# A change to a kernel

A Trainium2 kernel in Tile. Each change is traced through the code before it is run; then its result is given, and at the end why.

## The inputs

From the reference program:

~~~python
D_MODEL = 1024
BATCH = 1
SEQ = 512
DEPTH = 1
HEAD_DIM = 64
SB_HEADS = 8
DIL_PAIRS = ((128, 1), (512, 4), (2048, 16))
DIL_HEADS_PER_GROUP = 4
DIL_HEADS = DIL_HEADS_PER_GROUP * len(DIL_PAIRS)
SB_WIDTH = SB_HEADS * HEAD_DIM
DIL_WIDTH = DIL_HEADS * HEAD_DIM
DIL_OUT_WIDTH = DIL_HEADS_PER_GROUP * HEAD_DIM
IN_WIDTH = 3 * SB_WIDTH + 3 * DIL_WIDTH + 2 * D_MODEL
D_FF = ((8 * D_MODEL + 3 * 256 - 1) // (3 * 256)) * 256
Q_BLOCK = 128
RMS_EPS = 1e-6
ALIBI_MAX_BIAS = 8.0
SPLITS = tuple(int(c) for c in np.cumsum([SB_WIDTH, SB_WIDTH, SB_WIDTH, DIL_WIDTH, DIL_WIDTH, DIL_WIDTH, D_MODEL]))
kernel_name = "hybrid_stickbreak_dilated_gated"
_drawn_inputs = setup_inputs
def setup_inputs(seed: int = 0) -> dict:
    key = jax.random.key(seed)
    ks = jax.random.split(key, 11)
    f32 = jnp.float32
    def nrm(k, shape, fan_in):
        return jax.random.normal(k, shape, f32) * (fan_in ** -0.5)
    return {
        "x": jax.random.normal(ks[0], (BATCH, SEQ, D_MODEL), f32),
        "norm_mix_g": 1.0 + 0.01 * jax.random.normal(ks[1], (DEPTH, D_MODEL), f32),
        "w_in": nrm(ks[2], (DEPTH, D_MODEL, IN_WIDTH), D_MODEL),
        "w_sb_up": nrm(ks[3], (DEPTH, SB_WIDTH, D_MODEL), SB_WIDTH),
        "w_dil_up": nrm(ks[4], (DEPTH, DIL_OUT_WIDTH, D_MODEL), DIL_OUT_WIDTH),
        "w_out": nrm(ks[5], (DEPTH, D_MODEL, D_MODEL), D_MODEL),
        "norm_ffn_g": 1.0 + 0.01 * jax.random.normal(ks[6], (DEPTH, D_MODEL), f32),
        "w_ffn_in": nrm(ks[7], (DEPTH, D_MODEL, 2 * D_FF), D_MODEL),
        "w_ffn_out": nrm(ks[8], (DEPTH, D_FF, D_MODEL), D_FF),
        "norm_final_g": 1.0 + 0.01 * jax.random.normal(ks[9], (D_MODEL,), f32),
    }
def setup_inputs(seed=0):
    import zlib
    import numpy as np
    out = dict(_drawn_inputs(seed))
    spreads = {}
    factors = {'norm_mix_g': 8.0, 'norm_ffn_g': 7.821, 'norm_final_g': 5.701}
    for name, (base, spread) in spreads.items():
        noise = np.random.default_rng([zlib.crc32(name.encode()), seed]).standard_normal(out[name].shape)
        drawn = base * np.exp(spread * noise) if base else spread * noise
        out[name] = __import__('jax').numpy.asarray(drawn.astype(out[name].dtype))
    for name, factor in factors.items():
        out[name] = (out[name] * factor).astype(out[name].dtype)
    return out
~~~

## The kernel

This version passes the check below.

~~~python
import math
from contextlib import ExitStack, nullcontext
import concourse.bass as bass
import concourse.bass_isa as bass_isa
import concourse.tile as tile
from concourse import mybir
from concourse._compat import with_exitstack
from concourse.masks import make_identity
F32 = mybir.dt.float32
F32R = mybir.dt.float32r
BF16 = mybir.dt.bfloat16
AF = mybir.ActivationFunctionType
ALU = mybir.AluOpType
P = 128
S = 512
D = 1024
KD = D // P
DFF = 2816
KF = DFF // P
EPS = 1e-6
NEG = -(2.0 ** 100)
NOSYNC = mybir.DependencyInfo(mybir.DependencyClass.NoSync, mybir.DependencyReason.SCHED_ONLY)
BANKS = {"proj": 2, "att": 5, "o": 1}
RAW, NT, NR, NQ, NS = 3, 10, 9, 16, 10
@with_exitstack
def trunk_kernel(ctx, tc, xT, gains, w_in, w_up, w_o, w_f, w_d, bias, out):
    nc = tc.nc
    V, A, G, T = nc.vector, nc.scalar, nc.gpsimd, nc.tensor
    cp = ctx.enter_context(tc.tile_pool(name="cp", bufs=1))
    wp = ctx.enter_context(tc.tile_pool(name="wp", bufs=3))
    xp = ctx.enter_context(tc.tile_pool(name="xp", bufs=1))
    pp = ctx.enter_context(tc.tile_pool(name="pp", bufs=2, space=bass.MemoryType.PSUM))
    def bank(tag, name):
        return pp.tile([P, S], F32, tag=tag, name=name, bufs=BANKS[tag])
    warm = cp.tile([P, P], BF16)
    V.memset(warm, 0.0)
    pw = bank("o", "warm")
    for _ in range(9):
        T.matmul(pw, warm, warm.unsqueeze(1).to_broadcast([P, 4, P]), start=True, stop=True)
    A.preload_act_table_set("natural_log_exp_and_others")
    chunks = []
    def add_chunks(ap, n, per):
        for i in range(n):
            chunks.append((ap[i], per))
    add_chunks(w_in, 46, 1024)
    add_chunks(w_up, 8, 768)
    add_chunks(w_o, 8, 1024)
    add_chunks(w_f, 44, 1024)
    for f in range(KD):
        for o, n in ((0, 1024), (1024, 1024), (2048, 768)):
            chunks.append((w_d[f][:, o:o + n], n))
    raws, parts = {}, {}
    state = {"dma": 0, "split": 0}
    def dma_chunk(i):
        ap, n = chunks[i]
        r = wp.tile([P, 1024], F32, tag="raw", name=f"raw{i}", bufs=RAW)
        nc.sync.dma_start(out=r[:, :n], in_=ap)
        raws[i] = r
    def split_chunk(i):
        n = chunks[i][1]
        r = raws.pop(i)
        hi = wp.tile([P, 1024], F32R, tag="whi", name=f"whi{i}")
        lo = wp.tile([P, 1024], F32R, tag="wlo", name=f"wlo{i}")
        A.copy(hi[:, :n], r[:, :n])
        V.tensor_tensor(out=lo[:, :n], in0=r[:, :n], in1=hi[:, :n].bitcast(F32), op=ALU.subtract)
        parts[i] = (hi, lo)
    def weights(i, ahead=2):
        with tc.high_priority() if i > 4 else nullcontext():
            while state["split"] <= min(i + ahead, len(chunks) - 1):
                j = state["split"]
                while state["dma"] <= min(j + 2, len(chunks) - 1):
                    dma_chunk(state["dma"])
                    state["dma"] += 1
                split_chunk(j)
                state["split"] += 1
        return parts[i]
    def mm3(ps, shi, slo, mhi, mlo, first, last):
        T.matmul(ps, shi, mhi, start=first, stop=False)
        T.matmul(ps, shi, mlo, start=False, stop=False)
        T.matmul(ps, slo, mhi, start=False, stop=last)
    def split_to(hi, lo, src):
        A.copy(hi, src)
        V.tensor_tensor(out=lo, in0=src, in1=hi.bitcast(F32), op=ALU.subtract)
    xs, xh, xl = [], [], []
    sqp = ctx.enter_context(tc.tile_pool(name="sqp", bufs=2))
    gt = cp.tile([P, 24], F32)
    nc.gpsimd.dma_start(out=gt, in_=gains)
    def norm_split(k, x, gcol, hi, lo):
        g = gt[:, gcol + k:gcol + k + 1]
        i = A.mul(hi, x, g)
        V.scalar_tensor_tensor(out=lo, in0=x, scalar=g, in1=hi.bitcast(F32), op0=ALU.mult, op1=ALU.subtract)
        return i
    def norm_square(k, x, acc, name, after=None):
        sq = acc if k == 0 else sqp.tile([P, S], F32, tag="sq", name=f"sq{name}_{k}")
        i = A.activation(sq, x, AF.Square)
        if after is not None:
            tc.add_manual_dep(i.ins, after.ins.name, NOSYNC, reason="issue order")
        if k:
            G.tensor_tensor(out=acc, in0=acc, in1=sq, op=ALU.add)
    attp = tc.tile_pool(name="attp", bufs=1)
    ap_ = attp.__enter__()
    acc1 = cp.tile([P, S], F32, tag="acc", name="acc1")
    for i in range(2):
        raws[i] = wp.tile([P, 1024], F32, tag="raw", name=f"raw{i}", bufs=RAW)
        parts[i] = tuple(wp.tile([P, 1024], F32R, tag=f"w{t}", name=f"w{t}{i}") for t in ("hi", "lo"))
    state.update(dma=2, split=2)
    for k in range(KD):
        if k % 2 == 0:
            cs = slice(k * P, (k + 2) * P)
            for i in range(2):
                nc.sync.dma_start(out=raws[i][:, cs], in_=w_in[i][:, cs])
                if i == 0:
                    x = ap_.tile([P, S], F32, tag="t", name=f"x{k}", bufs=NT)
                    nc.sync.dma_start(out=x, in_=xT[k])
                    xs.append(x)
        else:
            x = ap_.tile([P, S], F32, tag="t", name=f"x{k}", bufs=NT)
            nc.sync.dma_start(out=x, in_=xT[k])
            xs.append(x)
    for k in range(KD):
        cs = slice(k * P, (k + 2) * P)
        if k % 2 == 0:
            split_to(parts[0][0][:, cs], parts[0][1][:, cs], raws[0][:, cs])
        hi = xp.tile([P, S], F32R, tag=f"xh{k}", name=f"xh{k}")
        lo = xp.tile([P, S], F32R, tag=f"xl{k}", name=f"xl{k}")
        last_split = norm_split(k, xs[k], 0, hi, lo)
        if k % 2 == 0:
            split_to(parts[1][0][:, cs], parts[1][1][:, cs], raws[1][:, cs])
        xh.append(hi)
        xl.append(lo)
    for k in range(KD):
        norm_square(k, xs[k], acc1, "1", last_split)
    ident = cp.tile([P, P], F32)
    make_identity(nc, ident)
    idb = cp.tile([P, P], BF16)
    V.tensor_copy(idb, ident)
    ones = cp.tile([P, P], F32)
    G.memset(ones, 1.0)
    mh = cp.tile([P, 8], F32)
    G.memset(mh, -0.5)
    tri0 = ap_.tile([P, S], F32, tag="t", name="tri0", bufs=NT)[:, :P]
    G.memset(tri0, -1.0)
    G.affine_select(out=tri0, in_=tri0, pattern=[[-1, P]], compare_op=ALU.is_ge, fill=0.0, base=0, channel_multiplier=1)
    tri = cp.tile([P, P], F32R)
    V.tensor_copy(tri, tri0)
    mask0 = ap_.tile([P, S], F32, tag="t", name="mask0", bufs=NT)[:, :2 * P].rearrange("p (a b) -> p a b", a=2)
    G.memset(mask0, NEG)
    G.affine_select(out=mask0, in_=mask0, pattern=[[0, 2], [-1, P]], compare_op=ALU.is_ge, fill=0.0, base=0, channel_multiplier=1)
    mask = cp.tile([P, 2, P], BF16)
    V.tensor_copy(mask, mask0)
    def blk(t, kind, c):
        if kind == 0:
            return t[:, c * P:(c + 1) * P]
        return t.rearrange("p (i c) -> p c i", c=4)[:, c, :]
    def row_factors(acc, sq, n, name):
        ps = bank("o" if name in "12" else "att", f"ss{name}")
        for t in (acc, sq):
            for j in range(n if t is not None else 0):
                T.matmul(ps[:, j:j + 1], blk(t, j // 4, j % 4), ones[:, 0:1], start=t is acc and j == 0,
                         stop=t is sq or sq is None, skip_group_check=True)
        ms = cp.tile([P, 8], F32, tag="ms", name=f"ms{name}")
        i = V.tensor_scalar(out=ms[:, :n], in0=ps[:, :n], scalar1=1.0 / D, scalar2=EPS, op0=ALU.mult, op1=ALU.add)
        r = cp.tile([P, 8], F32, tag="r", name=f"r{name}")
        G.tensor_tensor(out=r[:, :n], in0=ms[:, :n], in1=mh[:, :n], op=ALU.pow)
        return r, i
    def broadcast_rows(r, c0, n, name):
        dg = sqp.tile([P, S], F32, tag="sq", name=f"dg{name}")
        for c in range(n):
            d = dg[:, c * P:(c + 1) * P]
            if c % 2:
                A.mul(d, ident, r[:, c:c + 1])
            else:
                V.tensor_scalar_mul(d, ident, r[:, c:c + 1])
        ps = bank("o" if name in "12" else "att", f"rb{name}")
        T.matmul(ps[:, :n * P], ones, dg[:, :n * P], start=True, stop=True)
        return ps
    with tc.high_priority():
        r1, _ = row_factors(acc1, None, 8, "1")
        rbp = broadcast_rows(r1, 0, 4, "1")
        rb = cp.tile([P, S], F32, tag="rb", name="rb1")
        V.tensor_copy(rb, rbp)
    ci = [0]
    def next_weights(ahead=2):
        w = weights(ci[0], ahead)
        ci[0] += 1
        return w
    def product(ps, mh_, ml_, w, nk, first=True, last=True, k0=0):
        hi, lo = w
        for k in range(nk):
            cs = slice(k * P, (k + 1) * P)
            mm3(ps, hi[:, cs], lo[:, cs], mh_[k0 + k], ml_[k0 + k], first and k == 0, last and k == nk - 1)
    def proj_feature(name, scale=None, ps=None):
        if ps is None:
            ps = bank("proj", f"pj{name}")
            product(ps, xh, xl, next_weights(), KD)
        o = ap_.tile([P, S], F32, tag="qk", name=name, bufs=NQ)
        with tc.high_priority():
            if scale is None:
                V.tensor_tensor(out=o, in0=ps, in1=rb, op=ALU.mult)
            else:
                V.scalar_tensor_tensor(out=o, in0=ps, scalar=scale, in1=rb, op0=ALU.mult, op1=ALU.mult)
        return o
    def proj_token(name, kind, wide):
        v = ap_.tile([P, 4, wide], F32, tag=name, name=name)
        nk = 1024 // wide
        if wide == 512:
            banks = [bank("att", f"pv{name}{c}") for c in range(4)]
            order = [(j, c) for j in range(KD // nk) for c in range(4)]
            w = {}
        else:
            w = {0: next_weights(), 1: next_weights(1)}
            order = [(j, c) for c in range(4) for j in range(KD // nk)]
            banks = {}
        for j, c in order:
            if j not in w:
                w[j] = next_weights()
            if c not in banks if wide != 512 else False:
                banks[c] = bank("proj", f"pv{name}{c}")
            ps = banks[c][:, :wide]
            whi, wlo = w[j]
            for i in range(nk):
                k = j * nk + i
                cs = slice(i * wide, (i + 1) * wide)
                mm3(ps, blk(xh[k], kind, c), blk(xl[k], kind, c), whi[:, cs], wlo[:, cs], k == 0, k == KD - 1)
            if j == KD // nk - 1:
                with tc.high_priority():
                    A.mul(v[:, c, :], ps, r1[:, 4 * kind + c:4 * kind + c + 1])
        return v
    def tt(name):
        return ap_.tile([P, S], F32, tag="t", name=name, bufs=NT)
    def rt(name):
        return ap_.tile([P, S], F32R, tag="rr", name=name, bufs=NR)
    def stack(name):
        return ap_.tile([P, S], F32R, tag="st", name=name, bufs=NS)
    o_hi, o_lo = [], []
    def split_out(name, src):
        if name[0] == "s":
            hi = ap_.tile([P, S], F32R, tag=f"oh{name}", name=f"oh{name}")
            lo = ap_.tile([P, S], F32R, tag=f"ol{name}", name=f"ol{name}")
        else:
            hi, lo = stack(f"oh{name}"), stack(f"ol{name}")
        split_to(hi, lo, src)
        o_hi.append(hi)
        o_lo.append(lo)
    def sb_pair(n, q, k, v, hb):
        hs = [slice(0, 64), slice(64, 128)]
        ks, qa, qb = [], [], []
        for h in range(2):
            ks.append(stack(f"ks{n}{h}"))
            qa.append(stack(f"qa{n}{h}"))
            qb.append(stack(f"qb{n}{h}"))
            A.copy(ks[h][hs[0]], k[hs[h]])
            V.tensor_tensor(out=ks[h][hs[1]], in0=k[hs[h]], in1=ks[h][hs[0]].bitcast(F32), op=ALU.subtract)
            for r in hs:
                A.copy(qa[h][r], q[hs[h]])
                V.tensor_tensor(out=qb[h][r], in0=q[hs[h]], in1=qa[h][r].bitcast(F32), op=ALU.subtract)
        def score(ps, o, h, a, start):
            ps = ps[:, o:o + S - a * P]
            if a < 3:
                T.matmul(ps, ks[h][:, a * P:(a + 1) * P], qa[h][:, a * P:], start=start, stop=False, skip_group_check=True)
                T.matmul(ps, ks[h][:, a * P:(a + 1) * P], qb[h][:, a * P:], start=False, stop=False, skip_group_check=True)
            else:
                T.matmul(ps, k[hs[h], a * P:], q[hs[h], a * P:], start=start, stop=False, skip_group_check=True)
        def scores(name, parts, masked):
            ps = bank("att", f"z{n}{name}")
            for i, (h, a, o) in enumerate(parts):
                score(ps, o, h, a, i == 0)
            T.matmul(ps.rearrange("p (a b) -> p a b", b=P)[:, masked, :], idb, mask[:, :len(parts)], start=False, stop=False, skip_group_check=True)
            return ps
        def breaks(name, ps):
            t = tt(f"t{n}{name}")
            A.activation(t, ps, AF.Abs)
            A.activation(t, t, AF.Exp, scale=-1.0)
            A.activation(t, t, AF.Ln, bias=1.0)
            V.scalar_tensor_tensor(out=t, in0=ps, scalar=0.0, in1=t, op0=ALU.max, op1=ALU.add)
            hi, lo = rt(f"h{n}{name}"), rt(f"l{n}{name}")
            split_to(hi, lo, t)
            T.matmul(ps, tri, hi, start=False, stop=False, skip_group_check=True)
            T.matmul(ps, tri, lo, start=False, stop=True, skip_group_check=True)
            return ps, t
        def total(name, t):
            r = tt(f"r{n}{name}")
            G.partition_all_reduce(r, t, P, bass_isa.ReduceOp.add)
            return r
        def later(ps, t, cs, r):
            V.tensor_tensor(out=t[:, cs], in0=ps[:, cs], in1=r, op=ALU.subtract)
            A.activation(t[:, cs], t[:, cs], AF.Exp)
        def plain(ps, t, cols):
            v = lambda y: y.rearrange("p (a b) -> p a b", b=P)[:, cols, :]
            A.activation(v(t), v(ps), AF.Exp)
        z13 = [scores(f"x{h}", [(h, 1, 0), (h, 3, 384)], slice(0, 4, 3)) for h in range(2)]
        z2 = scores("y", [(0, 2, 0), (1, 2, 256)], slice(0, 4, 2))
        b13 = [breaks(f"x{h}", z13[h]) for h in range(2)]
        b2 = breaks("y", z2)
        r13 = [total(f"x{h}", b13[h][1]) for h in range(2)]
        r2 = total("y", b2[1])
        plain(*b2, slice(0, 4, 2))
        for h in range(2):
            o = 256 * h
            later(*b2, slice(o + 128, o + 256), r13[h][:, 384:512])
            G.tensor_tensor(out=r2[:, o + 128:o + 256], in0=r2[:, o + 128:o + 256], in1=r13[h][:, 384:512], op=ALU.add)
            plain(*b13[h], slice(0, 4, 3))
            later(*b13[h], slice(128, 384), r2[:, o:o + 256])
            G.tensor_tensor(out=r13[h][:, 128:384], in0=r13[h][:, 128:384], in1=r2[:, o:o + 256], op=ALU.add)
        z0 = [scores(f"z{h}", [(h, 0, 0)], slice(0, 1)) for h in range(2)]
        b0 = [breaks(f"z{h}", z0[h]) for h in range(2)]
        for h in range(2):
            plain(*b0[h], slice(0, 1))
            later(*b0[h], slice(128, 512), r13[h][:, 0:384])
        po = bank("o", f"o{n}")
        for a in range(4):
            for h in range(2):
                if a == 0:
                    m = b0[h][1]
                elif a == 1:
                    m = b13[h][1][:, 0:384]
                elif a == 2:
                    m = b2[1][:, 256 * h:256 * h + 256]
                else:
                    m = b13[h][1][:, 384:512]
                c = (hb + h) * 64
                T.matmul(po[hs[h], a * P:], v[:, a, c:c + 64], m, start=a == 0, stop=a == 3, skip_group_check=True)
        split_out(f"s{n}", po)
    def dil_pair(n, q, k, v):
        hs = [slice(0, 64), slice(64, 128)]
        ptiles = []
        for h in range(2):
            sl = 2 * n + h
            pr, tl = [], []
            for g in range(3):
                ps = bank("att", f"d{n}{h}{g}")
                for c in range(4):
                    T.matmul(blk(ps, g, c), blk(k[g][hs[h]], g, c), blk(q[g][hs[h]], g, c), start=True, stop=True)
                pr.append(ps)
            ps = bank("att", f"d{n}{h}3")
            for c in range(3):
                T.matmul(ps[:, (c + 1) * P:(c + 2) * P], blk(k[0][hs[h]], 0, c), blk(q[0][hs[h]], 0, c + 1), start=True, stop=True)
            pr.append(ps)
            for g in range(4):
                t = tt(f"p{n}{h}{g}")
                b = bt[:, sl, g, :]
                if g == 0:
                    vt = lambda y: y.rearrange("p (c i) -> p c i", c=4)
                    bb = b.unsqueeze(1).to_broadcast([P, 4, P])
                elif g < 3:
                    vt = lambda y: y.rearrange("p (i c) -> p i c", c=4)
                    bb = b.unsqueeze(2).to_broadcast([P, P, 4])
                else:
                    vt = lambda y: y[:, P:].rearrange("p (c i) -> p c i", c=3)
                    bb = b.unsqueeze(1).to_broadcast([P, 3, P])
                V.tensor_tensor(out=vt(t), in0=vt(pr[g]), in1=bb, op=ALU.add)
                tl.append(t)
            m = tt(f"m{n}{h}")
            V.tensor_tensor(out=m, in0=tl[0], in1=tl[1], op=ALU.max)
            V.tensor_tensor(out=m, in0=m, in1=tl[2], op=ALU.max)
            V.tensor_tensor(out=m[:, P:], in0=m[:, P:], in1=tl[3][:, P:], op=ALU.max)
            mb = tt(f"mb{n}{h}")
            G.partition_all_reduce(mb, m, P, bass_isa.ReduceOp.max)
            for g in range(4):
                s = slice(P if g == 3 else 0, S)
                V.tensor_tensor(out=tl[g][:, s], in0=tl[g][:, s], in1=mb[:, s], op=ALU.subtract)
                A.activation(tl[g][:, s], tl[g][:, s], AF.Exp)
            G.tensor_tensor(out=m, in0=tl[0], in1=tl[1], op=ALU.add)
            G.tensor_tensor(out=m, in0=m, in1=tl[2], op=ALU.add)
            G.tensor_tensor(out=m[:, P:], in0=m[:, P:], in1=tl[3][:, P:], op=ALU.add)
            ptiles.append((tl, m))
        pn = bank("o", f"n{n}")
        for g in range(3):
            for c in range(4):
                for h in range(2):
                    cl = (2 * n + h) * 64
                    T.matmul(blk(pn[hs[h]], g, c), v[g][:, c, cl:cl + 64], blk(ptiles[h][0][g], g, c),
                             start=g == 0 and c == 0, stop=False, skip_group_check=True)
        for c in range(3):
            for h in range(2):
                cl = (2 * n + h) * 64
                T.matmul(pn[hs[h], (c + 1) * P:(c + 2) * P], v[0][:, c, cl:cl + 64], ptiles[h][0][3][:, (c + 1) * P:(c + 2) * P],
                         start=False, stop=c == 2, skip_group_check=True)
        pl = bank("att", f"dl{n}")
        for h in range(2):
            T.matmul(pl[hs[h]], ones[:, :64], ptiles[h][1], start=True, stop=True)
        rl = tt(f"rl{n}")
        V.reciprocal(rl, pl)
        V.tensor_tensor(out=rl, in0=pn, in1=rl, op=ALU.mult)
        split_out(f"d{n}", rl)
    vs = None
    for n in range(4):
        first = [None, None]
        if n == 0:
            first = [bank("proj", f"first{i}") for i in range(2)]
            w = [next_weights(1 - i) for i in range(2)]
            for j in range(KD):
                for i in range(2):
                    cs = slice(j * P, (j + 1) * P)
                    mm3(first[i], w[i][0][:, cs], w[i][1][:, cs], xh[j], xl[j], j == 0, j == KD - 1)
        q = proj_feature(f"sq{n}", 0.125, first[0])
        k = proj_feature(f"sk{n}", None, first[1])
        if n == 0:
            vs = proj_token("vs", 0, 512)
        sb_pair(n, q, k, vs, 2 * n)
    bt = ap_.tile([P, 4, 512], F32, tag="vs", name="bt").rearrange("p a (b c) -> p a b c", b=4)
    nc.gpsimd.dma_start(out=bt.rearrange("p a b c -> p (a b c)"), in_=bias)
    qd, kd, vd = [], [], []
    for g in range(3):
        qd.append([proj_feature(f"dq{g}{i}", 0.125) for i in range(2)])
        kd.append([proj_feature(f"dk{g}{i}") for i in range(2)])
        if g == 0:
            vd.append(proj_token("vd0", 0, 256))
    v12 = proj_token("vd12", 1, 512)
    vd += [v12[:, :, 0:256], v12[:, :, 256:512]]
    for n in range(2):
        dil_pair(n, [t[n] for t in qd], [t[n] for t in kd], vd)
    gs, gd = [], []
    for f in range(KD):
        gs.append(proj_feature(f"gs{f}"))
        gd.append(proj_feature(f"gd{f}"))
    mhi, mlo = [], []
    for f in range(KD):
        whi, wlo = next_weights()
        p1 = bank("att", f"us{f}")
        product(p1, o_hi, o_lo, (whi, wlo), 4)
        p2 = bank("att", f"ud{f}")
        product(p2, o_hi, o_lo, (whi[:, 512:], wlo[:, 512:]), 2, k0=4)
        A.activation(gs[f], gs[f], AF.Sigmoid)
        A.activation(gd[f], gd[f], AF.Sigmoid)
        V.tensor_tensor(out=gs[f], in0=p1, in1=gs[f], op=ALU.mult)
        V.tensor_tensor(out=gd[f], in0=p2, in1=gd[f], op=ALU.mult)
        V.tensor_tensor(out=gs[f], in0=gs[f], in1=gd[f], op=ALU.add)
        hi = xp.tile([P, S], F32R, tag=f"xh{f}", name=f"mh{f}")
        lo = xp.tile([P, S], F32R, tag=f"xl{f}", name=f"ml{f}")
        split_to(hi, lo, gs[f])
        mhi.append(hi)
        mlo.append(lo)
    attp.__exit__(None, None, None)
    fp = ctx.enter_context(tc.tile_pool(name="fp", bufs=1))
    x2, uh, ul = [], [], []
    acc2 = cp.tile([P, S], F32, tag="acc", name="acc2")
    xall = fp.tile([P, KD, S], F32)
    for f in range(KD):
        x = xall[:, f, :]
        nc.gpsimd.dma_start(out=x, in_=xT[f])
        ps = bank("proj", f"po{f}")
        product(ps, mhi, mlo, next_weights(), KD)
        V.tensor_tensor(out=x, in0=ps, in1=x, op=ALU.add)
        hi = fp.tile([P, S], F32R, tag=f"uh{f}", name=f"uh{f}")
        lo = fp.tile([P, S], F32R, tag=f"ul{f}", name=f"ul{f}")
        norm_split(f, x, 8, hi, lo)
        norm_square(f, x, acc2, "2")
        x2.append(x)
        uh.append(hi)
        ul.append(lo)
    with tc.high_priority():
        r2, _ = row_factors(acc2, None, 4, "2")
        rbp2 = broadcast_rows(r2, 0, 4, "2")
        rb2 = cp.tile([P, S], F32, tag="rb", name="rb2")
        V.tensor_copy(rb2, rbp2)
    hh, hl = [], []
    for i in range(KF):
        pg = bank("att", f"pg{i}")
        product(pg, uh, ul, next_weights(), KD)
        pu = bank("att", f"pu{i}")
        product(pu, uh, ul, next_weights(), KD)
        a = fp.tile([P, S], F32, tag="fa", name=f"fa{i}", bufs=2)
        b = fp.tile([P, S], F32, tag="fb", name=f"fb{i}", bufs=2)
        V.tensor_tensor(out=a, in0=pg, in1=rb2, op=ALU.mult)
        A.activation(a, a, AF.Silu)
        V.tensor_tensor(out=b, in0=pu, in1=rb2, op=ALU.mult)
        V.tensor_tensor(out=a, in0=a, in1=b, op=ALU.mult)
        if i < KD:
            hi = xp.tile([P, S], F32R, tag=f"xh{i}", name=f"hh{i}")
            lo = xp.tile([P, S], F32R, tag=f"xl{i}", name=f"hl{i}")
        else:
            hi = fp.tile([P, S], F32R, tag=f"hh{i}", name=f"hh{i}")
            lo = fp.tile([P, S], F32R, tag=f"hl{i}", name=f"hl{i}")
        split_to(hi, lo, a)
        hh.append(hi)
        hl.append(lo)
    acc3 = cp.tile([P, S], F32, tag="acc", name="acc3")
    def finish_block(f, ps, cs):
        x = x2[f][:, cs]
        added = V.tensor_tensor(out=x, in0=ps[:, cs], in1=x, op=ALU.add)
        if f < KD - 1:
            sq = acc3 if f == 0 else sqp.tile([P, S], F32, tag="sq", name=f"sq3_{f}")
            A.activation(sq, x, AF.Square)
            if f:
                G.tensor_tensor(out=acc3, in0=acc3, in1=sq, op=ALU.add)
        else:
            A.activation(lsq[:, cs], x, AF.Square)
        A.mul(x, x, gt[:, 16 + f:17 + f])
        return added
    for f in range(KD - 1):
        ps = bank("proj", f"pd{f}")
        for j, nk in ((0, 8), (8, 8), (16, 6)):
            product(ps, hh, hl, next_weights(), nk, j == 0, j == 16, k0=j)
        finish_block(f, ps, slice(0, S))
    ws = [next_weights(2 - j) for j in range(3)]
    lsq = sqp.tile([P, S], F32, tag="sq", name="lsq")
    hs = S // 2
    def scale_rows(cs, rb3, rs3, parts, after=()):
        for i, (eng, f, n) in enumerate(parts):
            y = xall[:, f:f + n, cs]
            if eng is G:
                for j in range(n):
                    G.tensor_tensor(out=y[:, j], in0=y[:, j], in1=rs3, op=ALU.mult)
                continue
            op = V.tensor_tensor(out=y, in0=y, in1=rb3[:, :hs].unsqueeze(1).to_broadcast([P, n, hs]), op=ALU.mult)
            if after:
                tc.add_manual_dep(op.ins, after[min(i // 2, len(after) - 1)].ins.name, NOSYNC, reason="issue order")
        for _, f, n in parts:
            nc.sync.dma_start(out=out[f:f + n, :, cs].rearrange("f p t -> p f t"), in_=xall[:, f:f + n, cs])
    pending = None
    for half in range(2):
        cs = slice(half * hs, (half + 1) * hs)
        ps = bank("proj", f"pd7{half}")
        for w, j, nk in zip(ws, (0, 8, 16), (8, 8, 6)):
            product(ps[:, cs], [t[:, cs] for t in hh], [t[:, cs] for t in hl], w, nk, j == 0, j == 16, k0=j)
        added = finish_block(KD - 1, ps, cs)
        if half:
            pw = bank("proj", "warm2")
            for _ in range(4):
                T.matmul(pw, warm, warm.unsqueeze(1).to_broadcast([P, 4, P]), start=True, stop=True)
        r3, ms3 = row_factors(acc3[:, cs], lsq[:, cs], 2, f"3{half}")
        rb3 = broadcast_rows(r3, 0, 2, f"3{half}")
        rs3 = sqp.tile([P, S], F32, tag="sq", name=f"rs3{half}")[:, :hs]
        A.copy(rs3, rb3[:, :hs])
        if half:
            scale_rows(*pending, [(V, 0, 2), (V, 2, 2), (V, 4, 2), (G, 6, 2)], after=(added, ms3))
            scale_rows(cs, rb3, rs3, [(V, 0, 1), (V, 1, 2), (V, 3, 2), (G, 6, 2), (V, 5, 1)])
        pending = (cs, rb3, rs3)
def _layout(inputs, np):
    def feature(w, cols):
        k = w.shape[0] // P
        return w[:, cols].reshape(k, P, P).transpose(1, 0, 2).reshape(P, k * P)
    def token(w, wide):
        n = D * wide // (P * 1024)
        return list(w.reshape(n, D // (P * n), P, wide).transpose(0, 2, 1, 3).reshape(n, P, 1024))
    def fb(c0, i):
        return slice(c0 + i * P, c0 + (i + 1) * P)
    w = inputs["w_in"][0]
    ch = []
    for n in range(4):
        ch.append(feature(w, fb(0, n)))
        ch.append(feature(w, fb(512, n)))
        if n == 0:
            ch += token(w[:, 1024:1536], 512)
    for g in range(3):
        ch += [feature(w, fb(1536, 2 * g + i)) for i in range(2)]
        ch += [feature(w, fb(2304, 2 * g + i)) for i in range(2)]
        if g == 0:
            ch += token(w[:, 3072:3328], 256)
    ch += token(w[:, 3328:3840], 512)
    for f in range(KD):
        ch.append(feature(w, fb(3840, f)))
        ch.append(feature(w, fb(4864, f)))
    wf, wd = inputs["w_ffn_in"][0], inputs["w_ffn_out"][0]
    fch = []
    for i in range(KF):
        fch.append(feature(wf, fb(0, i)))
        fch.append(feature(wf, fb(DFF, i)))
    up = [np.concatenate([feature(inputs["w_sb_up"][0], fb(0, f)), feature(inputs["w_dil_up"][0], fb(0, f))], axis=1) for f in range(KD)]
    gains = [inputs[n].reshape(KD, P).transpose(1, 0) for n in ("norm_mix_g", "norm_ffn_g", "norm_final_g")]
    return {
        "in_xT_dram": inputs["x"][0].transpose(1, 0).reshape(KD, P, S),
        "in_gains_dram": np.concatenate(gains, axis=1),
        "in_w_in_dram": np.stack(ch),
        "in_w_up_dram": np.stack(up),
        "in_w_out_dram": np.stack([feature(inputs["w_out"][0], fb(0, f)) for f in range(KD)]),
        "in_w_ffn_in_dram": np.stack(fch),
        "in_w_ffn_out_dram": np.stack([feature(wd, fb(0, f)) for f in range(KD)]),
    }
def _alibi(np):
    slopes = np.exp2(-8.0 * np.arange(1, 13, dtype=np.float32) / np.float32(12)).astype(np.float32)
    kk, qq = np.arange(P)[:, None], np.arange(P)[None, :]
    t = np.zeros((P, 4, 4, P), np.float32)
    for h in range(4):
        same = (kk % 4) == (qq % 4)
        cases = [
            (slopes[h], qq - kk, qq >= kk, 1),
            (slopes[4 + h], qq - kk, qq >= kk, 4),
            (slopes[8 + h], qq // 4 - kk // 4, same & (qq >= kk), 16),
            (slopes[h], P + qq - kk, kk >= qq, 1),
        ]
        for g, (sl, dist, ok, dil) in enumerate(cases):
            t[:, h, g, :] = np.where(ok, -(sl * (dist * dil).astype(np.float32)), np.float32(-1e30))
    return t.reshape(P, 16 * P)
def kernel(**inputs):
    import numpy as np
    import concourse.bacc as bacc
    from concourse.bass_utils import run_bass_kernel_spmd
    inputs = {n: np.asarray(a) for n, a in inputs.items()}
    arrays = {n: np.ascontiguousarray(a) for n, a in _layout(inputs, np).items()}
    arrays["in_bias_dram"] = _alibi(np)
    nc = bacc.Bacc("TRN2", target_bir_lowering=False, num_devices=1)
    args = [nc.dram_tensor(n, a.shape, mybir.dt.from_np(a.dtype), kind="ExternalInput").ap() for n, a in arrays.items()]
    args.append(nc.dram_tensor("out_0_dram", (KD, P, S), F32, kind="ExternalOutput").ap())
    with tile.TileContext(nc, schedule_with_timeline_sim=True) as tc:
        trunk_kernel(tc, *args)
    r = run_bass_kernel_spmd(nc, [arrays], core_ids=[0])
    got = r.results[0]["out_0_dram"]
    return np.ascontiguousarray(got.reshape(D, S).transpose(1, 0)).reshape(1, S, D)
~~~

## The check

Each version is built for the chip and then run in the instruction-level simulator with its race detector on. The run must end, and the outputs must be finite and agree with the reference within bounds. A version can fail by a data race, a semaphore race, a deadlock, NaN or inf, wrong values, a read of memory that it has not written, or a refusal by the build. The simulator fills memory that was never written with NaN and refuses most reads of bytes that still belong to an earlier tile. Tile gives a tile its slot at its first write; tiles of one tag take their slots in the order in which the code first writes them, while other ready work may be reordered; a deadlock over slots is found when the kernel is built.

## Change 1, to the kernel above

~~~diff
--- before.py
+++ after.py
@@ -21,7 +21,7 @@
 NEG = -(2.0 ** 100)
 NOSYNC = mybir.DependencyInfo(mybir.DependencyClass.NoSync, mybir.DependencyReason.SCHED_ONLY)
 BANKS = {"proj": 2, "att": 5, "o": 1}
-RAW, NT, NR, NQ, NS = 3, 10, 9, 16, 10
+RAW, NT, NR, NQ, NS = 3, 12, 12, 16, 4
 @with_exitstack
 def trunk_kernel(ctx, tc, xT, gains, w_in, w_up, w_o, w_f, w_d, bias, out):
     nc = tc.nc
@@ -143,6 +143,8 @@
     G.affine_select(out=tri0, in_=tri0, pattern=[[-1, P]], compare_op=ALU.is_ge, fill=0.0, base=0, channel_multiplier=1)
     tri = cp.tile([P, P], F32R)
     V.tensor_copy(tri, tri0)
+    less = cp.tile([P, P], F32R)
+    V.tensor_scalar_mul(less, ones, -1.0)
     mask0 = ap_.tile([P, S], F32, tag="t", name="mask0", bufs=NT)[:, :2 * P].rearrange("p (a b) -> p a b", a=2)
     G.memset(mask0, NEG)
     G.affine_select(out=mask0, in_=mask0, pattern=[[0, 2], [-1, P]], compare_op=ALU.is_ge, fill=0.0, base=0, channel_multiplier=1)
@@ -244,29 +246,16 @@
         o_lo.append(lo)
     def sb_pair(n, q, k, v, hb):
         hs = [slice(0, 64), slice(64, 128)]
-        ks, qa, qb = [], [], []
-        for h in range(2):
-            ks.append(stack(f"ks{n}{h}"))
-            qa.append(stack(f"qa{n}{h}"))
-            qb.append(stack(f"qb{n}{h}"))
-            A.copy(ks[h][hs[0]], k[hs[h]])
-            V.tensor_tensor(out=ks[h][hs[1]], in0=k[hs[h]], in1=ks[h][hs[0]].bitcast(F32), op=ALU.subtract)
-            for r in hs:
-                A.copy(qa[h][r], q[hs[h]])
-                V.tensor_tensor(out=qb[h][r], in0=q[hs[h]], in1=qa[h][r].bitcast(F32), op=ALU.subtract)
-        def score(ps, o, h, a, start):
-            ps = ps[:, o:o + S - a * P]
-            if a < 3:
-                T.matmul(ps, ks[h][:, a * P:(a + 1) * P], qa[h][:, a * P:], start=start, stop=False, skip_group_check=True)
-                T.matmul(ps, ks[h][:, a * P:(a + 1) * P], qb[h][:, a * P:], start=False, stop=False, skip_group_check=True)
-            else:
-                T.matmul(ps, k[hs[h], a * P:], q[hs[h], a * P:], start=start, stop=False, skip_group_check=True)
-        def scores(name, parts, masked):
-            ps = bank("att", f"z{n}{name}")
-            for i, (h, a, o) in enumerate(parts):
-                score(ps, o, h, a, i == 0)
-            T.matmul(ps.rearrange("p (a b) -> p a b", b=P)[:, masked, :], idb, mask[:, :len(parts)], start=False, stop=False, skip_group_check=True)
-            return ps
+        zx = [bank("att", f"zx{n}{h}") for h in range(2)]
+        zy = bank("att", f"zy{n}")
+        def place(h, a):
+            if a == 2:
+                return zy[:, 256 * h:256 * h + 256]
+            return zx[h][:, 0:384] if a == 1 else zx[h][:, 384:512]
+        def score(ps, h, a, start):
+            T.matmul(ps, k[hs[h], a * P:(a + 1) * P], q[hs[h], a * P:], start=start, stop=False, skip_group_check=True)
+        def masked(ps, blocks, m):
+            T.matmul(ps.rearrange("p (a b) -> p a b", b=P)[:, blocks, :], idb, mask[:, :m], start=False, stop=False, skip_group_check=True)
         def breaks(name, ps):
             t = tt(f"t{n}{name}")
             A.activation(t, ps, AF.Abs)
@@ -275,51 +264,54 @@
             V.scalar_tensor_tensor(out=t, in0=ps, scalar=0.0, in1=t, op0=ALU.max, op1=ALU.add)
             hi, lo = rt(f"h{n}{name}"), rt(f"l{n}{name}")
             split_to(hi, lo, t)
-            T.matmul(ps, tri, hi, start=False, stop=False, skip_group_check=True)
-            T.matmul(ps, tri, lo, start=False, stop=True, skip_group_check=True)
-            return ps, t
-        def total(name, t):
-            r = tt(f"r{n}{name}")
-            G.partition_all_reduce(r, t, P, bass_isa.ReduceOp.add)
-            return r
-        def later(ps, t, cs, r):
-            V.tensor_tensor(out=t[:, cs], in0=ps[:, cs], in1=r, op=ALU.subtract)
-            A.activation(t[:, cs], t[:, cs], AF.Exp)
-        def plain(ps, t, cols):
-            v = lambda y: y.rearrange("p (a b) -> p a b", b=P)[:, cols, :]
-            A.activation(v(t), v(ps), AF.Exp)
-        z13 = [scores(f"x{h}", [(h, 1, 0), (h, 3, 384)], slice(0, 4, 3)) for h in range(2)]
-        z2 = scores("y", [(0, 2, 0), (1, 2, 256)], slice(0, 4, 2))
-        b13 = [breaks(f"x{h}", z13[h]) for h in range(2)]
-        b2 = breaks("y", z2)
-        r13 = [total(f"x{h}", b13[h][1]) for h in range(2)]
-        r2 = total("y", b2[1])
-        plain(*b2, slice(0, 4, 2))
+            return t, (hi, lo)
+        def take(ps, w, parts, cs, last=False):
+            for i, t in enumerate(parts):
+                T.matmul(ps, w, t[:, cs], start=False, stop=last and i == 1, skip_group_check=True)
+        for h, a, start in ((0, 2, True), (1, 1, True), (0, 1, True), (1, 3, False), (0, 3, False), (1, 2, False)):
+            score(place(h, a), h, a, start)
+        for h in range(2):
+            masked(zx[h], slice(0, 4, 3), 2)
+        masked(zy, slice(0, 4, 2), 2)
+        bx = [breaks(f"x{h}", zx[h]) for h in range(2)]
+        by = breaks("y", zy)
+        zz = [bank("att", f"zz{n}{h}") for h in range(2)]
+        for h in range(2):
+            score(zz[h], h, 0, True)
+        for h in range(2):
+            masked(zz[h], slice(0, 1), 1)
+        bz = [breaks(f"z{h}", zz[h]) for h in range(2)]
+        full = slice(0, S)
+        for h in range(2):
+            take(zx[h], tri, bx[h][1], full)
+        take(zy, tri, by[1], full)
         for h in range(2):
             o = 256 * h
-            later(*b2, slice(o + 128, o + 256), r13[h][:, 384:512])
-            G.tensor_tensor(out=r2[:, o + 128:o + 256], in0=r2[:, o + 128:o + 256], in1=r13[h][:, 384:512], op=ALU.add)
-            plain(*b13[h], slice(0, 4, 3))
-            later(*b13[h], slice(128, 384), r2[:, o:o + 256])
-            G.tensor_tensor(out=r13[h][:, 128:384], in0=r13[h][:, 128:384], in1=r2[:, o:o + 256], op=ALU.add)
-        z0 = [scores(f"z{h}", [(h, 0, 0)], slice(0, 1)) for h in range(2)]
-        b0 = [breaks(f"z{h}", z0[h]) for h in range(2)]
-        for h in range(2):
-            plain(*b0[h], slice(0, 1))
-            later(*b0[h], slice(128, 512), r13[h][:, 0:384])
+            take(zy[:, o + 128:o + 256], less, bx[h][1], slice(384, 512), h == 1)
+            take(zx[h][:, 256:384], less, bx[h][1], slice(384, 512))
+            take(zx[h][:, 128:384], less, by[1], slice(o, o + 256), True)
+        A.activation(by[0], zy, AF.Exp)
+        for h in range(2):
+            A.activation(bx[h][0], zx[h], AF.Exp)
+        for h in range(2):
+            take(zz[h], tri, bz[h][1], full)
+            take(zz[h][:, 128:512], less, bx[h][1], slice(0, 384))
+            take(zz[h][:, 256:512], less, by[1], slice(256 * h, 256 * h + 256))
+            take(zz[h][:, 384:512], less, bx[h][1], slice(384, 512), True)
+            A.activation(bz[h][0], zz[h], AF.Exp)
         po = bank("o", f"o{n}")
-        for a in range(4):
+        for a in (3, 2, 1, 0):
             for h in range(2):
                 if a == 0:
-                    m = b0[h][1]
+                    m = bz[h][0]
                 elif a == 1:
-                    m = b13[h][1][:, 0:384]
+                    m = bx[h][0][:, 0:384]
                 elif a == 2:
-                    m = b2[1][:, 256 * h:256 * h + 256]
+                    m = by[0][:, 256 * h:256 * h + 256]
                 else:
-                    m = b13[h][1][:, 384:512]
+                    m = bx[h][0][:, 384:512]
                 c = (hb + h) * 64
-                T.matmul(po[hs[h], a * P:], v[:, a, c:c + 64], m, start=a == 0, stop=a == 3, skip_group_check=True)
+                T.matmul(po[hs[h], a * P:], v[:, a, c:c + 64], m, start=a == 3, stop=a == 0, skip_group_check=True)
         split_out(f"s{n}", po)
     def dil_pair(n, q, k, v):
         hs = [slice(0, 64), slice(64, 128)]
~~~

### Trace

1. The diff, hunk by hunk.
- Hunk 1: `NT` 10→12 (tag "t"), `NR` 9→12 (tag "rr"), `NS` 10→4 (tag "st"), all in pool `attp`.
- Hunk 2: new tile `less` [128,128] F32R in `cp`, written by VectorE as `ones * -1`.
- Hunk 3: removes the `ks/qa/qb` stacks; scores become single fp32 matmuls on `k[hs[h]]`, `q[hs[h]]`; "att" banks `zx[0]`, `zx[1]`, `zy`; new `place`, `score`, `masked`.
- Hunk 4: `breaks` returns `t, (hi, lo)`; `total`, `later`, `plain` go; `take` accumulates `tri` and `less` products in PSUM; banks `zz[0..1]`; a new order of score matmuls; the `po` loop runs a = 3,2,1,0.

2. SBUF space. Each slot is 512×4 = 2048 B per partition. Old NT+NR+NS = 10+9+10 = 29 slots, new 12+12+4 = 28. `less` adds 512 B in `cp`. During `attp` the net is −1536 B. After `attp` closes, `less` still costs +512 B beside `fp`. That growth is small and no sum is formed.

3. Slots. Can any tag run out?
- "st": only `split_out` for names "d0", "d1" uses it now: `ohd0, old0, ohd1, old1` = 4, all live until the `ud{f}` products. `NS` = 4 holds them exactly.
- "rr": five `breaks` calls per pair give 10 tiles; `bx` hi/lo are read by the last `take` of the `zz` loop, so all 10 are live at once. 10 ≤ 12.
- "t": 5 per pair, 12 slots.
- "att": `zx[0]`, `zx[1]`, `zy`, `zz[0]`, `zz[1]` = 5 = `BANKS["att"]`. For n = 0, the four `pvvs` banks are released by `A.mul(v[:, c, :], ...)`, which needs nothing from `sb_pair`. For n = 1..3, the earlier banks are released by the Exp activations of pair n−1, which need nothing of pair n. No cycle forms.

4. `less`. It is written after `G.memset(ones, 1.0)` and first read in `take`. It is an SBUF F32R stationary operand paired with F32R `hi`/`lo`, as `tri` is. Written before read, dtype matched.

5. Written-bits in the score banks. The Trainium skill, "PSUM — Partial Sum Buffer", states that a first matmul clears the bits of the whole bank on the quadrants it writes, and that a matmul without the flag overwrites where the bit is clear and adds where it is set. All score outputs have 128 partitions.
- `zy`: (0,2,True) writes 0:256 and clears the bank; (1,2,False) overwrites 256:512.
- `zx[1]`: (1,1,True) writes 0:384; (1,3,False) writes 384:512.
- `zx[0]`: (0,1,True), then (0,3,False), the same columns.
Widths match `q[hs[h], a*P:]`: 384, 256, 128. Every column is written before `masked` adds. `masked` hits blocks {0,3} of `zx` and {0,2} of `zy`, the diagonal blocks. `zz[h]` gets all 512 columns with start=True, mask on block 0.

6. The arithmetic of `take`. `less` gives minus the column sum over 128 keys. In `zy`, columns o+128:o+256 are query block 3 and subtract key block 3 (`bx` 384:512). In `zx[h]`, columns 0:384 are query blocks 1..3: 256:384 subtracts key block 3, 128:384 subtracts key block 2 (`by` o:o+256). In `zz[h]`, 128:512 subtracts key block 1 (`bx` 0:384), 256:512 key block 2, 384:512 key block 3. This equals the old running sums `r2` and `r13`. `take` reads `hi`/`lo`, while the Exp overwrites only `t`, so the later `take` calls on `zz` still see the break terms. Masked scores at −2^100 give t = 0 and a final Exp of 0, so nothing becomes NaN.

7. `po` in reverse order. a = 3, h = 0 has start=True on partitions 0:64, columns 384:512; h = 1 likewise on 64:128, separate quadrants. a = 2 writes 256:512: it overwrites 256:384 (bits clear) and adds on 384:512. a = 1 overwrites 128:256 and adds above. a = 0 overwrites 0:128 and adds above. All 512 columns are written before `split_out`. The two heads are different column tiles with K = 128, which may share a bank. The sums are right.

8. Row tiles in one bank. `score` now contracts over 64 partitions: h = 0 reads partitions 0:64, h = 1 reads 64:128. The Trainium skill, "TensorE: Matmul & The Clock Gate", ties the row tile position to the operands' start partition and says matmuls in distinct row groups run concurrently; they start and end in program order, but they overlap. So h = 0 and h = 1 are different row tiles. Which bank receives both?
- `zx[h]` and `zz[h]`: one head each. In the old code the only 64-row score of `sb_pair` was a = 3 into `z13[h]`, also one head per bank, and the shared bank `z2` used the 128-row stacks `ks`, `qa`, `qb`. Removing the stacks removes that property.
- `zy`: (0,2) from row tile 0 and (1,2) from row tile 64, both on all four quadrants. The PSUM page states that different row tiles may not access one bank at the same time, that software must synchronise them, and, of two different engines, that disjoint columns still collide.

9. Does anything order the two `zy` writes? The traced sequence is:
1. row 0 → `zy`
2. row 64 → `zx[1]`
3. row 0 → `zx[0]`
4. row 64 → `zx[1]`
5. row 0 → `zx[0]`
6. row 64 → `zy`
Tile gives two TensorE instructions queue order only, which does not suffice across row tiles. No wait that covers 1 and no drain stands between 1 and 6. The spacing gives an indirect argument at best: if 3 must follow 1 in the same rows, and 6 starts after 3, then 1 has streamed out. That argument needs the traced order to survive. Tile may reorder ready work, and 2 to 5 write other tiles that need their own "att" slots, while 6 needs only `zy`, already allocated, and the same `q`, `k`. For n = 1..3 the five banks are held by pair n−1: `zy`, `zx[0]`, `zx[1]` free at their Exps in turn. With the first free bank going to the new `zy`, instruction 6 is ready while 2 still lacks a bank, so 1 and 6 can issue back to back. No `add_manual_dep` pins the order. The pair stays unordered.

10. Remaining places. ScalarE and VectorE reads of the banks in `breaks`, and the `take` writes after them, are cross-engine pairs on one tile, which Tile serialises by bank. The removed GpSimd reductions take only their own dependencies with them. Plain fp32 scores do not lose accuracy against the split form.

11. Weighing. Space, slots, written-bits and values all close on printed lines. One suspicion stays open: `score(place(0,2))` and `score(place(1,2))` write bank `zy` from two row tiles with queue order alone between them. It depends on the schedule rather than being certain, since the intervening matmuls may keep the two apart, but it is the only fault found and it would be met in the first `sb_pair` calls. The forecast is a PSUM bank conflict reported as a data race.

Verdict before the run: it fails with a data race (chance of passing: 36 in 100).

### Result

The version failed with a data race.

~~~text
PsumBankConflict: PSUM bank conflict (core 0): PE WRITE(zy0_435) and the earlier PE WRITE(zy0_435) both use PSUM bank 4, partitions 0-31, and nothing orders them: the earlier instruction is PE instruction #172 and engine PE is only synchronized with PE instructions through #159. PSUM collision: two Tensor Engine matmuls from different row tiles (stationary operands at SBUF partitions 0 and 64, tiling mode 64x128) write the same PSUM bank quadrant (partitions 0-127 and 0-127) without ordering. The PE array runs different row tiles of one tiling mode concurrently; on trn2 this is NRT error 1004 (PSUM_COLLISION) at 4 or more fp32 columns per matmul and silently wrong sums at 1-2 columns.
Prior Instruction I-436 :  PE Matmult wait:S[DVE_49]>=32 out=[dt.float32@zy0_435_set:[[512, 128], [1, 256]]] in=[dt.float32@sq0_284_set+256:[[512, 64], [1, 256]], dt.float32@sk0_286_set+256:[[512, 64], [1, 128]]] start_tensor_calc=True stop_tensor_calc=False tile_size=(64, 128) tile_position=(0, 0) 
Current Instruction I-441 :  PE Matmult out=[dt.float32@zy0_435_set+256:[[512, 128], [1, 256]]] in=[dt.float32@sq0_284_set+33024:[[512, 64], [1, 256]], dt.float32@sk0_286_set+33024:[[512, 64], [1, 128]]] start_tensor_calc=False stop_tensor_calc=False tile_size=(64, 128) tile_position=(64, 0) 
~~~

## Trying a fix

Step 9 of the trace found this fault. I-436 is the `(0, 2)` score into `zy0_435`, row tile (0, 0); I-441 is `(1, 2)`, row tile (64, 0), in the same bank 4. PE was synchronized only through #159, before #172. Each head needs its own `zy` bank.

~~~diff
--- before.py
+++ after.py
@@ -248,8 +248,8 @@
         hs = [slice(0, 64), slice(64, 128)]
         zx = [bank("att", f"zx{n}{h}") for h in range(2)]
-        zy = bank("att", f"zy{n}")
+        zy = [bank(tag, f"zy{n}{h}") for h, tag in enumerate(("att", "proj"))]
         def place(h, a):
             if a == 2:
-                return zy[:, 256 * h:256 * h + 256]
+                return zy[h][:, 0:256]
             return zx[h][:, 0:384] if a == 1 else zx[h][:, 384:512]
         def score(ps, h, a, start):
@@ -257,11 +257,11 @@
         def masked(ps, blocks, m):
             T.matmul(ps.rearrange("p (a b) -> p a b", b=P)[:, blocks, :], idb, mask[:, :m], start=False, stop=False, skip_group_check=True)
-        def breaks(name, ps):
-            t = tt(f"t{n}{name}")
+        def breaks(name, ps, wide=S):
+            t = tt(f"t{n}{name}")[:, :wide]
             A.activation(t, ps, AF.Abs)
             A.activation(t, t, AF.Exp, scale=-1.0)
             A.activation(t, t, AF.Ln, bias=1.0)
             V.scalar_tensor_tensor(out=t, in0=ps, scalar=0.0, in1=t, op0=ALU.max, op1=ALU.add)
-            hi, lo = rt(f"h{n}{name}"), rt(f"l{n}{name}")
+            hi, lo = rt(f"h{n}{name}")[:, :wide], rt(f"l{n}{name}")[:, :wide]
             split_to(hi, lo, t)
             return t, (hi, lo)
@@ -269,11 +269,12 @@
             for i, t in enumerate(parts):
                 T.matmul(ps, w, t[:, cs], start=False, stop=last and i == 1, skip_group_check=True)
-        for h, a, start in ((0, 2, True), (1, 1, True), (0, 1, True), (1, 3, False), (0, 3, False), (1, 2, False)):
+        for h, a, start in ((0, 2, True), (1, 1, True), (0, 1, True), (1, 3, False), (0, 3, False), (1, 2, True)):
             score(place(h, a), h, a, start)
         for h in range(2):
             masked(zx[h], slice(0, 4, 3), 2)
-        masked(zy, slice(0, 4, 2), 2)
+        for h in range(2):
+            masked(zy[h], slice(0, 1), 1)
         bx = [breaks(f"x{h}", zx[h]) for h in range(2)]
-        by = breaks("y", zy)
+        by = [breaks(f"y{h}", zy[h][:, 0:256], 256) for h in range(2)]
         zz = [bank("att", f"zz{n}{h}") for h in range(2)]
         for h in range(2):
@@ -285,11 +286,13 @@
         for h in range(2):
             take(zx[h], tri, bx[h][1], full)
-        take(zy, tri, by[1], full)
-        for h in range(2):
-            o = 256 * h
-            take(zy[:, o + 128:o + 256], less, bx[h][1], slice(384, 512), h == 1)
+        half = slice(0, 256)
+        for h in range(2):
+            take(zy[h][:, half], tri, by[h][1], half)
+        for h in range(2):
+            take(zy[h][:, 128:256], less, bx[h][1], slice(384, 512), True)
             take(zx[h][:, 256:384], less, bx[h][1], slice(384, 512))
-            take(zx[h][:, 128:384], less, by[1], slice(o, o + 256), True)
-        A.activation(by[0], zy, AF.Exp)
+            take(zx[h][:, 128:384], less, by[h][1], half, True)
+        for h in range(2):
+            A.activation(by[h][0], zy[h][:, half], AF.Exp)
         for h in range(2):
             A.activation(bx[h][0], zx[h], AF.Exp)
@@ -297,5 +300,5 @@
             take(zz[h], tri, bz[h][1], full)
             take(zz[h][:, 128:512], less, bx[h][1], slice(0, 384))
-            take(zz[h][:, 256:512], less, by[1], slice(256 * h, 256 * h + 256))
+            take(zz[h][:, 256:512], less, by[h][1], half)
             take(zz[h][:, 384:512], less, bx[h][1], slice(384, 512), True)
             A.activation(bz[h][0], zz[h], AF.Exp)
@@ -308,5 +311,5 @@
                     m = bx[h][0][:, 0:384]
                 elif a == 2:
-                    m = by[0][:, 256 * h:256 * h + 256]
+                    m = by[h][0]
                 else:
                     m = bx[h][0][:, 384:512]
~~~

No bank now receives both heads' score tiles before a reader releases it. "att" still holds 5 banks; `zy[1]` borrows one of two "proj" banks, released by its Exp before later projections need it in code order. Each pair now takes 6 of 12 "t" slots and all 12 "rr" slots. The full "rr" tag and the borrowed bank are the new risks, but every release precedes the next need. A hidden value fault remains possible; passing is likelier. Chance of passing: 85 in 100.

The patched version passed the check.

The run confirms that the patched version builds, raises no bank conflict and agrees with the reference; it was not run on a chip. The patch cures the fault: each head's `a == 2` score has its own bank. It keeps the change, but gives up one "proj" bank until the Exp of `zy[1]`, and all 12 "rr" slots go to one pair. The code shows no further place to mend: `zx[h]` and `zz[h]` take one head each.

## Why change 1 failed

The rule that decides the case stands in the message and in the Trainium skill, "PSUM — Partial Sum Buffer": different row tiles may not use one bank at once, and software must synchronise them.

In the original kernel the shared bank `z2` was protected by the 128-row stacks `ks`, `qa`, `qb`; the only 64-row score of `sb_pair` went to `z13[h]`, one head per bank.

The message names this collision for trn2 as well; whether these two writes overlap on silicon was not tested.

The trace in hindsight. The forecast was right, by the real cause. Steps 8 and 9 decided it, and they hold.

One clause is false for this check: step 11 allows that the intervening matmuls may keep the two writes apart, but the detector asks for synchronization, not spacing, and reported the pair in the first call (n = 0). Step 9's back-to-back issue for n = 1..3 was not needed, and the run, which stopped at n = 0, did not test it.

The failing run did not test steps 5 to 7. The patched version keeps the same `take` sums and the reversed `po` loop, and its outputs agree with the reference; for the second head's `a == 2` score it sets start=True in a bank of its own, where step 5 relied on an overwrite in the shared `zy`.

To carry over. When a change makes matmuls contract over fewer than 128 rows from different start partitions, such as 0 and 64 here, list which PSUM tile each row tile writes. Writes from different row tiles of one tiling mode into the same quadrants of one bank need separate banks or real synchronization. Disjoint columns do not help, and the 64-row matmuls that stood between the two writes here did not order them.
